# A change to a kernel

A Trainium2 kernel in raw Bass. Each change is traced through the code before it is run; then its result is given, and at the end why.

## The inputs

From the reference program:

~~~python
D_MODEL = 1024
BATCH = 1
SEQ = 512
DEPTH = 2
MEM_LEN = 256
EPS = 1e-6
SSM_HEADS = 16
SSM_HEAD_DIM = 64
D_SSM = SSM_HEADS * SSM_HEAD_DIM
SSM_GROUPS = 4
SSM_STATE = 128
SSM_CONV = 4
SSM_CHUNK = 128
CONV_CH = D_SSM + 2 * SSM_GROUPS * SSM_STATE
MLA_HEADS = 16
QK_NOPE = 64
QK_ROPE = 32
V_DIM = 64
Q_LORA = 384
KV_LORA = 256
D_ATTN = MLA_HEADS * V_DIM
ROPE_THETA = 10000.0
Q_BLOCK = 128
D_MIX = D_SSM + D_ATTN
_O1 = D_SSM
_O2 = _O1 + CONV_CH
_O3 = _O2 + SSM_HEADS
_O4 = _O3 + Q_LORA
_O5 = _O4 + KV_LORA
D_IN = _O5 + QK_ROPE
IN_SPLITS = (_O1, _O2, _O3, _O4, _O5)
MEM_HEADS = 4
MEM_HEAD_DIM = D_MODEL // MEM_HEADS
D_FF = 2816
FFN_CONV = 3
CTX_LEN = 256
GRID_W = 64
N_MIXERS = 3
HEAD_DIM = 64
N_HEADS = D_MODEL // HEAD_DIM
N_KV_HEADS = max(1, N_HEADS // 4)
NA_WIN_H = 8
NA_WIN_W = 16
NA_QCOLS = 16
NA_KCOLS = NA_QCOLS + NA_WIN_W
SWA_RADIUS = 128
D_FF_2 = ((8 * D_MODEL // 3 + 127) // 128) * 128
CONV_W = 3
RMS_EPS = 1e-6
NEG_INF = -1e30
def setup_inputs(seed=0):
    out = dict(first_inputs(seed))
    for name, value in second_inputs(seed + 1).items():
        if name != "x":
            out[name + "_2"] = value
    return out
def setup_inputs(seed=0):
    import zlib
    import numpy as np
    out = dict(_drawn_inputs(seed))
    spreads = {}
    factors = {'ssm_norm': 3.758,
     'q_norm': 4.401,
     'attn_out_norm': 3.351,
     'norm_mem_q': 8.0,
     'norm_mem_kv': 8.0,
     'norm_ffn': 3.464,
     'ffn_conv_b': 3.363,
     'g_attn_2': 8.0,
     'g_ffn_2': 6.501,
     'na_g_q_2': 8.0,
     'na_g_k_2': 8.0,
     'na_rpb_2': 6.698,
     'swa_g_q_2': 8.0,
     'swa_g_k_2': 8.0,
     'swa_sink_2': 8.0,
     'ffn_conv_b_2': 6.983}
    for name, (base, spread) in spreads.items():
        noise = np.random.default_rng([zlib.crc32(name.encode()), seed]).standard_normal(out[name].shape)
        drawn = base * np.exp(spread * noise) if base else spread * noise
        out[name] = jnp.asarray(drawn.astype(out[name].dtype))
    for name, factor in factors.items():
        out[name] = (out[name] * factor).astype(out[name].dtype)
    return out
~~~

## The kernel

This version passes the check below. Parts that the changes do not touch are left out, as marked.

~~~python
from contextlib import ExitStack
import numpy as np
import concourse.bass as bass
from concourse import mybir
F32 = mybir.dt.float32
F32R = mybir.dt.float32r
I32 = mybir.dt.int32
ALU = mybir.AluOpType
ACT = mybir.ActivationFunctionType
AX = mybir.AxisListType
P = 128
SEQ, CTX, DM = 512, 256, 1024
LAYERS = 2
KD = DM // P
QB = SEQ // P
EPS = 1e-6
SSM_HEADS, SSM_DIM, GROUPS, STATE = 16, 64, 4, 128
PER_GROUP = SSM_HEADS // GROUPS
# ... lines 19 to 22 left out
MLA_HEADS, PAIRS = 16, 8
MEM = 256
MEM_HEADS = 4
FF = 2816 // P
FTAPS = 3
HEADS, HD, KV_HEADS = 16, 64, 4
KV_CHUNKS = KV_HEADS * HD // P
GRID_W, WIN_H, WIN_W = 64, 8, 16
# ... lines 31 to 33 left out
TILE = 1024
# ... lines 35 to 60 left out
class Linear:
    def __init__(self, key, tile0, split0, chunk0, n_m, n_k):
        self.tile0, self.split0, self.chunk0, self.n_m, self.n_k = tile0, split0, chunk0, n_m, abs(n_k)
        self.split = key[0] not in WHOLE
        self.per_m = -(-n_k // 8) if n_k else 1
# ... lines 66 to 72 stand in the diff
    for key, n_m, n_k in linears():
        lin = at[key] = Linear(key, tile, split, chunk, n_m, n_k)
# ... lines 75 to 78 left out
        lin.freed = chunk
# ... lines 80 to 105 left out
def build(nc, a_stream, a_x, a_mem, a_ctx, a_pos, a_cols, a_const, a_bias, a_mod, a_out):
    L, n_tiles = place_linears()
    COL, n_cols = columns()
    with ExitStack() as stack:
# ... lines 110 to 124 left out
        sq = sb("sq", [P, 4, SEQ])
# ... lines 126 to 130 left out
        prob, probT = quarters[:, 0:2, :], quarters[:, 2:4, :]
# ... lines 132 to 147 left out
        inv_row = sb("inv_row", [P, P])
# ... lines 149 to 160 left out
        ps = stack.enter_context(nc.psum_tensor("ps", [P, 8, 512], F32))
        psf = ps[:, :, :].rearrange("p b n -> p (b n)")
        def cut(at, *shape, of=arena):
            n = int(np.prod(shape))
            assert at + n <= ARENA
            v = of[:, at:at + n]
            return v if len(shape) == 1 else v.rearrange(
                "p (" + " ".join("abc"[:len(shape)]) + ") -> p " + " ".join("abc"[:len(shape)]),
                **{k: s for k, s in zip("abc", shape)})
# ... lines 170 to 173 left out
        def col(key, i=0):
# ... lines 175 to 179 left out
        w_high, w_rest = cut_parts(18432, 2, TILE), cut_parts(20480, 2, TILE)
# ... lines 181 to 220 left out
        o_high, oc_high, z_high, z_rest = cut_parts(0, KD, SEQ), cut_parts(16384, KD, CTX), cut_parts(4096, KD, SEQ), cut_parts(8192, KD, SEQ)
# ... lines 222 to 238 left out
        S = {}
# ... lines 240 to 255 left out
        def wait(eng, name, value):
            if not isinstance(value, int) or value > 0:
                eng.wait_ge(S[name] if isinstance(name, str) else name, value)
# ... lines 259 to 270 left out
            def __init__(self, n_chunks, width, features, exact=False, bank=4, pooled=False, tail=1, halves=True, turned=None, columns=1, slots=conv, late=False):
                self.i = len(norms)
                self.n, self.w, self.features, self.exact, self.bank = n_chunks, width, features, exact, bank
                self.columns, self.slots = columns, slots
                self.squares = 0 if not columns else n_chunks - 1 if pooled else n_chunks
                self.adds = n_chunks if pooled else max(0, n_chunks - tail - 1) if columns else 0
                self.tail = 0 if pooled else tail
                self.sums = 1 + self.tail if columns else 0
                self.halves = halves
                self.turned = turned
                self.turned0 = sum(m.turned is not None for m in norms)
                self.counted = columns < 2 and not late
                self.normed0 = sum(m.n * m.counted for m in norms)
                self.half0 = sum(m.n for m in norms if m.halves)
                self.sq0 = sum(m.squares for m in norms)
                self.add0 = sum(m.adds for m in norms)
                self.mm0 = sum(m.sums for m in norms)
                self.exact0 = sum(m.exact for m in norms)
                self.done = self.normed0 + n_chunks
                norms.append(self)
# ... lines 291 to 301 left out
            def ready(self, k):
                return [("normed", self.normed0 + k + 1)]
        class Unscaled:
            def __init__(self, n, gain_of, high, rest):
                self.at, self.scaled, self.gain_of, self.high, self.rest = n * KD, n // 2 * 2, gain_of, high, rest
# ... lines 307 to 320 left out
                dve.wait_ge(S["tile_used"], lin.split0 + j + 1)
                dve.tensor_tensor(to(j), ps[:, j, :], rstd[:, :], ALU.mult).then_inc(S[name], 1)
        def squares_act(act, nm, src, ready, chunks=None, before={}):
# ... lines 324 to 335 left out
        def squares_pool(pool, nm, chunks=None):
# ... lines 337 to 344 left out
        def norm_pe(pe, nm, only=None):
            wait(pe, "std_ready", nm.i)
            wait(pe, "var_ready", nm.exact0)
            parts = [(std[:, :nm.w], "sq_added", nm.add0 + nm.adds)] if nm.adds else []
            parts += [(sq[:, k % 4, :nm.w], "sq_ready", nm.sq0 + k + 1) for k in range(nm.adds + bool(nm.adds), nm.n)]
            for n, (part, name, value) in enumerate(parts):
                if only and n not in only:
                    continue
                pe.wait_ge(S[name], value)
                if nm.turned is None:
                    mm = pe.matmul(ps[:, nm.bank, :nm.w], ones, part, start=n == 0, stop=n == len(parts) - 1)
                else:
                    c = nm.columns
                    weights = ones[:, 0:1] if c == 1 else pair_of_ones[:, n, :]
                    for t in range(nm.w // P):
                        at = (n * 4 + t) * c
                        mm = pe.matmul(ps[:, nm.bank, at:at + c], part[:, t * P:(t + 1) * P], weights, start=True, stop=True)
                mm.then_inc(S["norm_mm"], 1)
            assert len(parts) == nm.sums
# ... lines 364 to 416 left out
        def scale_dve(dve, nm, src, gain_of, dst, chunks=None, ready=lambda k: ()):
# ... lines 418 to 491 left out
            wait(act, "tile_used" if turns(lin, i, c) else "tile_half", i * 4 + (lin.split0 + c - 1))
# ... lines 493 to 498 left out
            wait(act, "tile_used", i * 4 + (lin.split0 + c - 1))
# ... lines 500 to 523 left out
        def rests(eng, lin, also=None):
# ... lines 525 to 533 left out
        def highs(act, lin, then={}):
# ... lines 535 to 538 left out
        def three(pe, out, w_h, w_r, x_h, x_r, start, stop):
            pe.matmul(out, w_h, x_h, start=start, stop=False)
            pe.matmul(out, w_h, x_r, start=False, stop=False)
            return pe.matmul(out, w_r, x_h, start=False, stop=stop)
        def banks_of(lin, n_tok=4):
            if lin.n_k:
                return {m % steps(lin): lin.chunk0 + m + 1 for m in range(lin.n_m)}
            return {half * n_tok + tok: lin.chunk0 + half + 1 for half in range(lin.freed - lin.chunk0) for tok in range(n_tok)}
        def twin_pe(pe, lin, nm, rhs, width, m0, after):
            for k in range(KD):
# ... lines 549 to 555 left out
                            pe.wait_ge(S["raw_used"], lin.tile0 + m + 1)
# ... lines 557 to 564 left out
                for m in (m0, m0 + 1):
                    mm = pe.matmul(ps[:, m, :width], w_high[:, (lin.tile0 + m) % 2, block], x_r, start=False, stop=k == KD - 1)
                    if k == 3:
                        mm.then_inc(S["tile_half"], 1)
                    elif k == KD - 1:
                        mm.then_inc(S["tile_used"], 1)
        def unscaled_pe(pe, lin, pre, between, after):
            for n, (m, k0) in enumerate([(0, 0), (1, 0), (0, 4), (1, 4)]):
                t = (lin.tile0 + m) % 2
                if k0 == 0:
                    pe.wait_ge(S["raw_half"], lin.split0 + m + 1)
                    wait(pe, "lin_free", after[m])
                else:
                    pe.wait_ge(S["raw_used"], lin.tile0 + m + 1)
                for k in range(k0, k0 + 4):
                    block = slice(k * P, (k + 1) * P)
                    pe.wait_ge(S["pre_rest"], pre.at + k + 1)
                    mm = three(pe, ps[:, m, :], w_high[:, t, block], w_rest[:, t, block], pre.high[k], pre.rest[k], k == 0, k == KD - 1)
# ... lines 583 to 589 stand in the diff
            def chunk(i, j):
                first = isinstance(i, int) and i == 0 and j == 0
# ... lines 592 to 594 left out
                else:
                    pe.wait_ge(S["lin_free"], lin.chunk0 + i * u + (j + 1 - u))
                for k in range(lin.n_k):
# ... lines 598 to 603 left out
                    if k % 8 == 0 and lin.split:
                        pe.wait_ge(S["raw_half"], i * u + (lin.split0 + j * lin.per_m + k // 8 + 1))
                    elif k % 8 == 4 and lin.split:
                        pe.wait_ge(S["raw_used"], i * u + t + 1)
# ... lines 608 to 617 left out
                    elif k % 8 == 3 and lin.split:
                        mm.then_inc(S["tile_half"], 1)
# ... lines 620 to 625 stand in the diff
                    elif twin and first and j < (4 if pre else 2):
                        if j % 2 == 0:
                            twin_pe(pe, lin, twin, rhs, width, j, after)
# ... lines 629 to 639 left out
        def hooks(**at):
            def hook(i, j, u=4):
                if isinstance(i, int) and f"c{i * u + j}" in at:
                    at[f"c{i * u + j}"]()
            return hook
        def linear_each(eng, lin, op, half=None, tail=False, head=1, ahead=0):
            u = steps(lin)
            def made(i, j):
# ... lines 648 to 666 left out
        def rows_pe(pe, lin, lhs, n_tok, width, ready=lambda k: (), hook={}, after=None, bank=0):
# ... lines 668 to 676 left out
                        pe.wait_ge(S["raw_used"], lin.tile0 + t + 1)
# ... lines 678 to 691 left out
                        mm.then_inc(S["tile_half"], 1)
                mm.then_inc(S["tile_used"], 1)
                if t in hook:
                    hook[t]()
        def rows_act(act, lin, n_tok, width, dst, then={}, bank=0):
# ... lines 697 to 702 left out
                    act.wait_ge(S["tile_used"], lin.split0 + t + 1)
# ... lines 704 to 710 left out
            def __init__(self, n, u0, units):
                self.n, self.u0, self.units = n, u0, units
                self.scores, self.turned = (4 * 512, 5 * 512), (6 * 512, 7 * 512)
                self.prob, self.probT = prob, probT
# ... lines 715 to 724 left out
        def att_pe(pe, A, p, half, par, first, last, fill={}):
# ... lines 726 to 775 left out
        def att_dve(dve, A, p, half, par, first, last, then={}):
# ... lines 777 to 805 left out
        def att_act(act, A, p, half, par, first, last, then={}):
# ... lines 807 to 833 left out
        MLA_UNITS, MEM_UNITS, NA_UNITS, SWA_UNITS = 2 * QB, MEM_HEADS * QB, QB + CTX // P, QB
        per_layer = PAIRS * MLA_UNITS + MEM_UNITS
        U_MLA = [l * per_layer for l in range(LAYERS)]
        U_MEM = [l * per_layer + PAIRS * MLA_UNITS for l in range(LAYERS)]
        U_NA = LAYERS * per_layer
        U_SWA = U_NA + PAIRS * NA_UNITS
# ... lines 840 to 843 left out
        INV_SWA = INV_NA + PAIRS * NA_UNITS
        class MlaUnit:
            def __init__(self, l, p, n):
                self.b, self.a, self.par = n // 2, n % 2, p % 2
                self.u = p * MLA_UNITS + n
                self.at = U_MLA[l] + self.u
                self.head = l * MLA_HEADS + 2 * p + self.a
                self.pair = l * PAIRS + p
                self.w = (self.b + 1) * P
                self.biased = B_MLA[l] + self.u + 1
                self.scores = ps[:, 3 + self.u % 3, 0:self.w]
                self.turned = ps[:, 6 + self.u % 2, 0:self.w]
                self.prob = conv[:, self.u % 4, 0:self.w]
                self.probT = quarters[:, self.u % 4, 0:self.w]
                self.c = slice(self.u % 4, self.u % 4 + 1)
# ... lines 859 to 889 left out
                pool.tensor_tensor(mw_rest[section], ring[:, t % RING, slice(*SECTIONS[section])], mw_high[section].bitcast(F32), ALU.subtract)                    .then_inc(S["raw_used" if section == 2 else "mw_rest"], 1)
# ... lines 891 to 917 left out
                    pe.wait_ge(S["raw_used"], lin.tile0 + 2 * p + 1)
# ... lines 919 to 999 left out
            dve.wait_ge(S["tile_used"], L["z", l].split0 + KD)
# ... lines 1001 to 1064 left out
                    act.wait_ge(S["raw_used"], lin.tile0 + p * 2 + 1)
# ... lines 1066 to 1069 left out
                act.wait_ge(S["raw_used"], lin.tile0 + p * 2 + 2)
# ... lines 1071 to 1238 left out
            def products(g):
                if g >= 2:
                    pe.wait_ge(S["b_evac"], l * GROUPS + g - 1)
                for c in range(QB):
                    cc = slice(c * P, (c + 1) * P)
                    mm = pe.matmul(ps[:, 4 + g % 2, cc], xbc[:, KD + g, cc], xbc[:, KD + GROUPS + g, cc], start=True, stop=True)
                mm.then_inc(S["cb_done"], 1)
# ... lines 1246 to 1372 left out
            def products(*groups):
                for g in groups:
                    dve.wait_ge(S["cb_done"], l * GROUPS + g + 1)
                    dve.tensor_copy(cbm[:, g, :], ps[:, 4 + g % 2, :]).then_inc(S["cb_evac"], 1)
# ... lines 1377 to 1484 left out
        for key in (("up2", 0), ("upc", 0), ("up2", 1)):
            TAPS_AT[key] = at
            at += (FTAPS - 2) * 2 * FF
        def taps_dve(dve, lin, base0, taps0, width, taps, then=None, half=None, head=1):
# ... lines 1489 to 1504 left out
        def up_act(act, lin, key_w, key_b, base_tap, pair0, width, down, then=None, head=1, pre=None):
# ... lines 1506 to 1526 left out
        def up_pool(pool, lin, pair0, width, down, split=True, then=None, head=1, ahead=0):
# ... lines 1528 to 1552 left out
        for key in (("down", 0), ("down", 1), ("down2", 0), ("downc", 0), ("down2", 1)):
# ... lines 1554 to 1556 left out
        def down_pe(pe, key, width, ready, hook={}):
# ... lines 1558 to 1567 left out
                        mm.then_inc(S["tile_half"], 1)
                        pe.wait_ge(S["raw_used"], lin.tile0 + n + 1)
# ... lines 1570 to 1576 left out
                mm.then_inc(S["tile_used"], 1)
                if n in hook:
                    hook[n]()
        def down_tiles(lin, eng, body, used=True):
            for n in range(lin.tiles):
                if used:
                    eng.wait_ge(S["tile_used"], lin.split0 + n + 1)
# ... lines 1584 to 1589 left out
                    act.wait_ge(S["tile_used"], L[key].split0 + n - 1)
# ... lines 1591 to 1597 left out
        def down_act(act, key, pair0, width, then={}, inputs_first=False):
# ... lines 1599 to 1608 left out
        def down_dve(dve, key, to, width, gate=None, then={}, split=False):
            lin = L[key]
            def add(half):
                for m in range(4 * half, 4 * half + 4):
                    if gate is None:
                        ins = dve.tensor_tensor(to[:, m, :], to[:, m, :], ps[:, m, :width], ALU.add)
                    else:
                        ins = dve.scalar_tensor_tensor(out=to[:, m, :], in0=ps[:, m, :width], scalar=gate(m), in1=to[:, m, :],
                                                       op0=ALU.mult, op1=ALU.add)
                    ins.then_inc(S["lin_free"], 1)
            def body(n):
# ... lines 1620 to 1623 left out
                if n % PAIRS_G == PAIRS_G - 1:
                    dve.wait_ge(S["tile_used"], lin.split0 + n + 1)
# ... lines 1626 to 1631 left out
        def down_pool(pool, key, then={}, inputs=None):
# ... lines 1633 to 1639 left out
                    then[n]()
            down_tiles(lin, pool, body, False)
# ... lines 1642 to 1650 stand in the diff
                    then(i, j)
            linear_each(dve, lin, op, half)
# ... lines 1653 to 1710 left out
        MOD_HEAD = 3
# ... lines 1712 to 1735 left out
        def copy_act(act, lin, to, width, func=ACT.Copy, scale=1.0, then={}, skip=0):
# ... lines 1737 to 1745 left out
        O_OUT, O_NA, O_SWA = [l * KD for l in range(LAYERS)], LAYERS * KD, LAYERS * KD + 2 * KD
# ... lines 1747 to 1751 left out
            dve.tensor_tensor(to, of_, top.bitcast(F32), ALU.subtract).then_inc(S["o_rest"], 1)
        def out_tile(n):
            return n // 8 * 4 + n % 4, n % 8 >= 4
        def out_pe(pe, l, hook={}):
            lin = L["out", l]
            wait(pe, "lin_free", lin.chunk0)
            def products(n, k):
                m, scan = out_tile(n)
                t, block = (lin.tile0 + n) % 2, slice(k * P, (k + 1) * P)
                if k == 0:
                    pe.wait_ge(S["raw_half"], lin.split0 + n + 1)
                elif k == 4:
                    pe.wait_ge(S["raw_used"], lin.tile0 + n + 1)
                x_h, x_r = (z_high[:, k, :], z_rest[:, k, :]) if scan else (o_high[:, k, :], h_parts[:, k, :])
                mm = three(pe, ps[:, m % 4, :], w_high[:, t, block], w_rest[:, t, block], x_h, x_r, k == 0, k == KD - 1)
                if k == 3:
                    mm.then_inc(S["tile_half"], 1)
                elif k == KD - 1:
                    mm.then_inc(S["tile_used"], 1)
# ... lines 1771 to 1787 left out
        def out_residual_dve(dve, l, to, tiles, then={}):
# ... lines 1789 to 1791 left out
                dve.wait_ge(S["tile_used"], lin.split0 + n + 1)
                dve.tensor_tensor(ps[:, m % 4, :], ps[:, m % 4, :], scan_row if scan else attn_row, ALU.mult).then_inc(S["out_scaled"], 1)
                dve.wait_ge(S["out_scaled"], l * lin.tiles + n + 1)
                dve.tensor_tensor(to[:, m, :], to[:, m, :], ps[:, m % 4, :], ALU.add).then_inc(S["lin_free" if scan else "part_out"], 1)
# ... lines 1796 to 1842 left out
        N = []
# ... lines 1844 to 1853 left out
        PRE = {("small", 0): Unscaled(0, lambda k: col(("norm_mix", 0), k), *pre_small),
# ... lines 1855 to 1864 left out
        for key in (("qc", 0), ("kc", 0), ("q", 0), ("k", 0), ("q", 1), ("k", 1), ("kc", 1)):
# ... lines 1866 to 1873 left out
        def qk_pe(pe, key, rhs, width, ready=lambda k: (), also=None, after=None, midway=None, finish=True):
            q0 = QK_AT[key]
            def hook(i, j):
# ... lines 1877 to 1890 left out
        def qk_act(act, key, width, scaled, behind_first=None):
            q0 = QK_AT[key]
            scale, bias = (1.0, "hd_eps") if scaled else (1.0 / HD, "eps")
            def op(i, j, m):
                if not (isinstance(i, int) and i == 0):
                    act.wait_ge(S["qsq_mm"], q0 + i * 4 + (j - 3))
                ins = act.activation(sq[:, j, :width], ps[:, L[key].bank + j, :width], ACT.Square)
                if key[1] == 0:
                    ins = act.activation(conv_parts[:, j, :width], ps[:, L[key].bank + j, :width], ACT.Square)
# ... lines 1900 to 1907 left out
        def qk_dve(dve, key, width, dst, gain_of, then=None, half=None):
            q0 = QK_AT[key]
            def op(i, j, m):
                dve.wait_ge(S["lin_free"], L[key].chunk0 + m)
# ... lines 1912 to 1917 left out
                    then(m)
            linear_each(dve, L[key], op, half)
# ... lines 1920 to 1929 stand in the diff
                    for heads in [(0, 1)] if block.w <= 512 else [(0,), (1,)]:
                        self.units.append(Unit(n, block, heads, len(self.units)))
# ... lines 1932 to 1936 left out
                return psf[:, at:at + un.step * len(un.heads)].rearrange("p (a k) -> p a k", a=len(un.heads))[:, :, 0:un.w]
# ... lines 1938 to 1943 stand in the diff
        class Block:
            def __init__(self, p, kv, w, q, k, v, to, view=lambda t: t, add=()):
                self.p, self.kv, self.w, self.q, self.k, self.v, self.to, self.view, self.add = p, kv, w, q, k, v, to, view, add
        class Unit:
            def __init__(self, block, of_, heads, n):
# ... lines 1949 to 1955 stand in the diff
                for lo, hi, key in un.of.k:
                    for i, a in enumerate(un.heads):
                        for at, end in ((lo, hi),) if hi <= 512 or lo >= 512 else ((lo, 512), (512, hi)):
                            mm = pe.matmul(D.scores(n)[:, i, at:end], un.of.q(heads_of(a)), k2[heads_of(a), un.of.kv[a], key + at - lo:key + end - lo],
                                           start=True, stop=True)
                mm.then_inc(S["sc_done"], 1)
            def turn(n):
                pe.wait_ge(S["p_done"], D.u0 + n + 1)
                wait(pe, "pt_ready", D.u0 + n)
# ... lines 1965 to 1969 left out
            def values(n):
# ... lines 1971 to 1974 left out
                pe.wait_ge(S["ri_ready"], D.inv0 + v + 1)
                wait(pe, D.evac, v)
# ... lines 1977 to 1980 left out
                if v in D.value_ready:
                    wait(pe, *D.value_ready[v])
# ... lines 1983 to 1989 stand in the diff
            N = len(D.units)
            for name, value in D.ready:
# ... lines 1992 to 1996 left out
            for n in range(N):
                if n >= 2:
# ... lines 1999 to 2007 stand in the diff
            wait(act, "pt_done", D.u0 + n - 1)
            wait(act, "ri_ready", D.inv0 + un.block - 1)
            for i, a in enumerate(un.heads):
                ins = act.activation(D.cut(D.prob, n)[:, i, :], D.scores(n)[:, i, :], ACT.Exp, bias=top2[:, un.block % 2, a:a + 1],
                                     accum_out=sum2[:, un.block % 2, a:a + 1])
            ins.then_inc(S["p_done"], 1)
        def duo_copy_act(act, D, n):
# ... lines 2015 to 2021 stand in the diff
            dve.tensor_copy(inv_row[:, :], psf[:, INVERSE:INVERSE + P]).then_inc(S["inv_row"], 1)
            dve.wait_ge(S["inv_row"], at)
            dve.wait_ge(S["pv_done"], D.v0 + v + 1)
            dve.tensor_tensor(block.to, block.view(psf[:, VALUES:VALUES + P]), block.view(inv_row[:, :]), ALU.mult).then_inc(S[D.evac], 1)
        def na_blocks():
            out = []
            for p in range(PAIRS):
# ... lines 2029 to 2046 left out
                    con.append(Block(p, (p, p), CTX, q, [(0, CTX, SEQ)], lambda kb, a, cols_of=cols_of: v2[:, QB + kb, cols_of(a)],
                                     hc[:, p, b * P:(b + 1) * P]))
# ... lines 2049 to 2055 stand in the diff
                pool.dma_start(bias_of[p % 2][:, a, :, :], a_bias[2 * p + a]).then_inc(bias_in[p % 2], 16)
        def na_pool(pool):
            pool.wait_ge(S["tile_used"], L["v", 0].split0 + L["v", 0].tiles)
            for half in range(2):
                pool.wait_ge(S["lin_free"], L["v", 0].chunk0 + half + 1)
                cs = slice(half * 512, half * 512 + 512)
                pool.tensor_copy(v2_shifted[0:64, :, cs], v2[64:P, 0:3, cs]).then_inc(S["shifted"], 1)
                pool.tensor_copy(v2_shifted[64:P, :, cs], v2[0:64, 1:4, cs]).then_inc(S["shifted"], 1)
            for p in range(2, PAIRS):
# ... lines 2065 to 2071 stand in the diff
                un = NA.units[n]
                dve.wait_ge(S["sc_done"], U_NA + n + 1)
                for lo, hi, bias in un.of.add:
                    dve.wait_ge(bias_in[un.of.p % 2], 32 * (un.of.p // 2 + 1))
# ... lines 2076 to 2079 left out
                dve.tensor_reduce(top2[:, un.block % 2, un.c], NA.scores(n), AX.X, ALU.max, negate=True).then_inc(S["nm_ready"], 1)
            def inverse(v):
                dve.wait_ge(S["p_done"], U_NA + v + 1)
# ... lines 2083 to 2086 left out
            N = len(NA.units)
# ... lines 2088 to 2099 left out
        def na_act(act):
# ... lines 2101 to 2104 left out
            N = len(NA.units)
            for n in range(N + 1):
                if n < N:
                    duo_exps_act(act, NA, n)
                if n > 0:
                    duo_copy_act(act, NA, n - 1)
# ... lines 2111 to 2122 stand in the diff
        def rope2_pe(pe, m):
            pe.wait_ge(S["lin_free"], L["q", 1].chunk0 + m + 1 if m < KD else L["k", 1].chunk0 + m - KD + 1)
# ... lines 2125 to 2136 left out
        def key_slots(kv):
            own, turned = kv // 2, KV_CHUNKS + kv // 2
# ... lines 2139 to 2165 left out
            return out
        SWA = Duo(U_SWA, INV_SWA, swa_blocks(), swa_prob, swa_probT, "swa_evac",
# ... lines 2168 to 2174 stand in the diff
                un, c = SWA.units[n], SWA.units[n].c
                at, v = 2 * un.of.p, un.block % 2
                dve.wait_ge(S["sc_done"], U_SWA + n + 1)
# ... lines 2178 to 2182 left out
                dve.tensor_reduce(raw2[:, v, c], SWA.scores(n), AX.X, ALU.max, negate=True).then_inc(S["max_raw"], 1)
                dve.wait_ge(S["max_raw"], n + 1)
                dve.tensor_tensor(top2[:, v, c], raw2[:, v, c], nsink[:, at + c.start:at + c.stop], ALU.min).then_inc(S["nm_ready"], 1)
            def inverse(n):
# ... lines 2187 to 2189 left out
                dve.wait_ge(S["p_done"], U_SWA + n + 1)
# ... lines 2191 to 2200 left out
            N, per = len(SWA.units), len(SWA.units) // PAIRS
# ... lines 2202 to 2211 left out
        def swa_act(act):
            def high_of_pair(p):
                o_high_act(act, O_SWA + p, "swa_evac", (p + 1) * SWA_UNITS, o_high[:, p, :], h[:, p, :])
            N, per = len(SWA.units), len(SWA.units) // PAIRS
            for n in range(N + 1):
                if n < N:
                    un = SWA.units[n]
                    duo_exps_act(act, SWA, n)
                    for a in un.heads:
                        ins = act.activation(esink[:, un.block % 2, a:a + 1], cols[:, COL["sink"] + 2 * un.of.p + a:COL["sink"] + 2 * un.of.p + a + 1],
                                             ACT.Exp, bias=top2[:, un.block % 2, a:a + 1])
                    ins.then_inc(S["sink_exp"], 1)
                if n > 0:
# ... lines 2225 to 2231 stand in the diff
            return (lambda k: t[:, k, :]) if w is None else (lambda k: t[:, k, 0:w])
        def pair_of(high_of, rest_of):
            return lambda k: (high_of(k), rest_of(k))
# ... lines 2235 to 2240 left out
        HP, HCP = of(h_parts), of(hc_parts)
# ... lines 2242 to 2244 left out
        def freed(lin):
# ... lines 2246 to 2250 left out
        def gate(l, t, v):
            return lambda m: mod[:, l, t + m, v:v + 1] if isinstance(m, int) else mod[:, l, bass.ds(m + t, 1), v:v + 1]
# ... lines 2253 to 2285 left out
        block = stack.enter_context(nc.Block())
# ... lines 2287 to 2302 left out
        def _(pe):
            pe.wait_ge(S["const_in"], 16)
            for l in range(LAYERS):
                n = N[l]
                mix = pair_of(HP, rest_of(rest_mix))
                if l == 0:
# ... lines 2309 to 2311 left out
                    linear_pe(pe, L["small", l], mix, SEQ, after={m: 0 for m in range(4)}, twin=n["mix"], pre=PRE["small", l],
                              between={1: lambda: spread_pe(pe, n["mix"])})
                else:
# ... lines 2315 to 2317 left out
                    linear_pe(pe, L["small", l], mix, SEQ, after={m: L["down", l - 1].chunk0 + 4 for m in range(4)}, twin=n["mix"],
                              pre=PRE["small", l], between={0: mix_sums, 1: lambda: spread_pe(pe, n["mix"])})
# ... lines 2320 to 2334 left out
                linear_pe(pe, L["up", l], pair_of(HP, rest_of(rest_ffn)), SEQ, after=banks_of(L["mo", l]),
                          twin=n["ffn"], pre=PRE["up", l], between={0: lambda: norm_pe(pe, n["ffn"]), 1: lambda: spread_pe(pe, n["ffn"])})
                hook = mod_down_pe(pe, l)
# ... lines 2338 to 2346 left out
            for l in range(LAYERS):
                n = N2[l]
                v_w = 512 if l == 0 else KV_HEADS * HD
                if l == 0:
# ... lines 2351 to 2357 left out
                    sums = qk_pe(pe, ("q", l), pair_of(HP, lat), SEQ, n["a"].split, after=banks_of(L["kc", l]), midway=(7, sums[1]), finish=False)
                    sums = qk_pe(pe, ("k", l), pair_of(HP, lat), SEQ, after=banks_of(L["q", l]), midway=(7, sums[1]), finish=False)
                    k_free = L["k", l].chunk0
# ... lines 2361 to 2369 stand in the diff
                    linear_pe(pe, L["upc", l], pair_of(HCP, rest_of(rest_ctx)), CTX, n["fc"].split, head=NEXT,
                              after={m: L["down2", l].chunk0 + 4 for m in range(4)},
                              hook=hooks(c9=lambda: norm_pe(pe, N2[1]["a"]), c11=lambda: spread_pe(pe, N2[1]["a"])))
                    down_pe(pe, ("downc", l), CTX, lambda half: N2[1]["a"].ready(KD - 1) if half else [])
                else:
# ... lines 2375 to 2377 left out
                    def context_sums():
                        pe.wait_ge(S["lin_free"], L["downc", 0].freed)
                        norm_pe(pe, n["ac"])
                    sums = qk_pe(pe, ("q", l), pair_of(HP, lat), SEQ, n["a"].split, after={m: L["downc", 0].chunk0 + 4 for m in range(4)},
                                 midway=(6, context_sums), also=rotate(0), finish=False)
                    sums = qk_pe(pe, ("k", l), pair_of(HP, lat), SEQ, after=banks_of(L["q", l]), midway=sums, also=rotate(KD), finish=False)
                    sums = qk_pe(pe, ("kc", l), pair_of(HCP, con), CTX, n["ac"].split, also=rotate(ROT0),
                                 after={m: L["q", l].chunk0 + 4 + L["kc", l].bank + m + 1 for m in range(KV_CHUNKS)}, midway=(7, sums[1]), finish=False)
                    rows_pe(pe, L["vc", l], tokens_of(HCP, con), CTX // P, v_w, hook={0: sums[1]}, after={m: L["k", l].freed for m in range(CTX // P)})
# ... lines 2387 to 2393 stand in the diff
                    down_pe(pe, ("down2", l), SEQ, lambda half: ())
        @block.vector
        def _(dve):
            for l in range(LAYERS):
# ... lines 2398 to 2406 left out
                if l == 0:
                    dve.wait_ge(S["tables_in"], 16)
                    dve.tensor_copy(blocks_r, K("blocks")).then_inc(S["blocks_ready"], 1)
# ... lines 2410 to 2505 left out
        def _(act):
# ... lines 2507 to 2601 left out
            for l in range(LAYERS):
# ... lines 2603 to 2638 left out
                else:
# ... lines 2640 to 2642 left out
                    rows_act(act, L["vc", l], CTX // P, v_w, context_to, {L["vc", l].tiles - 1: lambda: act.wait_ge(S["lin_free"], L["kc", l].freed)})
# ... lines 2644 to 2653 left out
                act.dma_start(a_out[:, k, :], x[:, k, :]).then_inc(S["stored"], 16)
            act.wait_ge(S["stored"], 16 * KD)
# ... lines 2656 to 2662 stand in the diff
            def na_first_bias(i, j):
                if (i, j) == (1, 0):
                    pool.wait_ge(S["lin_free"], L["k", 0].freed)
# ... lines 2666 to 2692 left out
            for key in ("qc", "kc"):
                repeat(pool, KD // 4, lambda i: [head_squares_pool(pool, (key, 0), CTX, i, j) for j in range(4)])
            for key in ("q", "k"):
# ... lines 2696 to 2702 stand in the diff
            up_pool(pool, L["upc", 0], PAIR0["upc", 0], CTX, ("downc", 0), split=False, then=next_pool(pool), head=NEXT)
            down_pool(pool, ("downc", 0), {16: lambda: squares_pool(pool, N2[1]["ac"])}, inputs=CTX)
            def rotate(first):
                return lambda i, j: rope2_pool(pool, first + i * 4 + j - 3) if 0 <= first + i * 4 + j - 3 < ROT0 else None
            rests(pool, L["q", 1], rotate(0))
            rests(pool, L["k", 1], rotate(KD))
            rests(pool, L["kc", 1], rotate(ROT0))
# ... lines 2710 to 2716 stand in the diff
    k, m = w.shape
    nk, nm = k // P, m // P
# ... lines 2719 to 2724 left out
    width = min(512, m)
# ... lines 2726 to 2772 left out
        for key in ("k", "kc"):
            put((key, l), tiles_of(k))
        for key in ("v", "vc"):
# ... lines 2776 to 2795 left out
        for key, name in (("norm_mix", "norm_mix"), ("conv_w", "ssm_conv_w"), ("conv_b", "ssm_conv_b"), ("ssm_norm", "ssm_norm"),
                          ("q_norm", "q_norm"), ("kv_norm", "kv_norm"), ("attn_norm", "attn_out_norm"), ("mq_norm", "norm_mem_q"),
                          ("mkv_norm", "norm_mem_kv"), ("ffn_norm", "norm_ffn"), ("b_mod", "b_mod_2"), ("g_attn", "g_attn_2"),
                          ("g_ffn", "g_ffn_2")):
# ... lines 2800 to 2854 left out
        first = np.clip(col[q] - WIN_W // 2, 0, GRID_W - WIN_W)[:, None]
# ... lines 2856 to 2885 left out
~~~

## The check

Each version is built for the chip and then run in the instruction-level simulator with its race detector on. The run must end, and the outputs must be finite and agree with the reference within bounds. A version can fail by a data race, a semaphore race, a deadlock, NaN or inf, wrong values, a read of memory that it has not written, or a refusal by the build. The simulator fills memory that was never written with NaN and refuses most reads of bytes that still belong to an earlier tile. The race detector takes semaphore waits and drains, with what follows from them, as order. Queue order serves between TensorE's matmuls and transposes, except in the row-tile case below; on another engine it does not order a compute instruction's write after an earlier compute instruction's read, whatever the distance. It also counts as data races, when nothing orders them, two engines on one PSUM bank and 32-partition quadrant, reads included; two matmuls from different row tiles of one tiling mode into one bank and quadrant; and two Pool instructions in which different Q7 cores both read or both write the same 16 partitions, the cores being counted from each operand's start partition. A wait on an engine's compute instruction covers its earlier compute instructions. Most reads of SBUF or PSUM bytes last written under another tensor's name are refused, padding included.

## Change 1, to the kernel above

~~~diff
--- before.py
+++ after.py
@@ -66,7 +66,7 @@
         self.tiles = n_m * self.per_m if n_k >= 0 else 2 * self.n_k // 2
         self.done = tile0 + self.tiles
         self.pairs = n_k < 0
-        self.bank = KV_CHUNKS if key == ("kc", 1) else 0
+        self.bank = {("kc", 1): KV_CHUNKS, ("o", 0): 4, ("o", 1): 4}.get(key, 0)
         self.used, self.used0 = ("tile_used", split0) if self.split else ("raw_used", tile0)
 def place_linears():
     at, tile, split, chunk = {}, 0, 0, 0
@@ -583,7 +583,7 @@
                 mm.then_inc(S["tile_used" if k0 else "tile_half"], 1)
                 if n in between:
                     between[n]()
-        def linear_pe(pe, lin, rhs, width, ready=lambda k: (), hook=None, midway=None, after=None, finish=True, head=1, twin=None, pre=None, between={}):
+        def linear_pe(pe, lin, rhs, width, ready=lambda k: (), hook=None, midway=None, after=None, finish=True, head=1, twin=None, pre=None, between={}, made=0):
             u = steps(lin)
             if after is None:
                 wait(pe, "lin_free", lin.chunk0)
@@ -620,6 +620,8 @@
             def step(i, js):
                 for j in js:
                     first = isinstance(i, int) and i == 0
+                    if first and j < made:
+                        continue
                     if pre and first and j < 2:
                         if j == 0:
                             unscaled_pe(pe, lin, pre, between, after)
@@ -1642,9 +1644,9 @@
         def residual_dve(dve, lin, to, width, gate=None, then=None, half=None):
             def op(i, j, m):
                 if gate is None:
-                    ins = dve.tensor_tensor(to[:, m, :], to[:, m, :], ps[:, j, :width], ALU.add)
+                    ins = dve.tensor_tensor(to[:, m, :], to[:, m, :], ps[:, lin.bank + j, :width], ALU.add)
                 else:
-                    ins = dve.scalar_tensor_tensor(out=to[:, m, :], in0=ps[:, j, :width], scalar=gate(m), in1=to[:, m, :],
+                    ins = dve.scalar_tensor_tensor(out=to[:, m, :], in0=ps[:, lin.bank + j, :width], scalar=gate(m), in1=to[:, m, :],
                                                    op0=ALU.mult, op1=ALU.add)
                 ins.then_inc(S["lin_free"], 1)
                 if then:
@@ -1920,10 +1922,11 @@
         def by_columns(v, natural):
             dims = dict(g=GRID_W // STRIPE, r=SEQ // GRID_W, c=STRIPE)
             return v.rearrange("p (r g c) -> p r g c" if natural else "p (g r c) -> p r g c", **dims)
-        TURNED, VALUES, INVERSE = 5 * 512, 7 * 512, 4 * 512
+        TURNED, VALUES, INVERSE = 5 * 512, 7 * 512, 7 * 512 + 256
         class Duo:
-            def __init__(self, u0, inv0, blocks, prob, probT, evac, ready, turn_ready, value_ready={}):
+            def __init__(self, u0, inv0, blocks, prob, probT, evac, ready, turn_ready, value_ready={}, last_probT=None):
                 self.u0, self.inv0, self.blocks, self.evac = u0, inv0, blocks, evac
+                self.last_probT = last_probT
                 self.prob, self.probT, self.ready, self.turn_ready, self.value_ready = prob, probT, ready, turn_ready, value_ready
                 self.units = []
                 for n, block in enumerate(blocks):
@@ -1938,6 +1941,8 @@
             def turned(self, n):
                 un = self.units[n]
                 return psf[:, TURNED:TURNED + un.step * len(un.heads)].rearrange("p (a k) -> p a k", a=len(un.heads))[:, :, 0:un.w]
+            def turned_to(self, n):
+                return self.cut(self.last_probT if self.last_probT and n >= len(self.units) - LAST_UNITS else self.probT, n)
             def cut(self, tiles, n):
                 un = self.units[n]
                 return tiles[n % len(tiles)][:, 0:un.step * len(un.heads)].rearrange("p (a k) -> p a k", a=len(un.heads))[:, :, 0:un.w]
@@ -1949,7 +1954,28 @@
                 self.block, self.of, self.heads, self.n, self.w = block, of_, heads, n, of_.w
                 self.step = 512 if len(heads) == 2 else 640
                 self.c = slice(heads[0], heads[-1] + 1)
-        def duo_pe(pe, D):
+        LAST_UNITS = 6
+        def early_output(pe, lin, rhs, ready):
+            def products(m, *chunks):
+                t = lin.tile0 + m
+                for k in chunks:
+                    if k == 0:
+                        pe.wait_ge(S["raw_half"], lin.split0 + m + 1)
+                    elif k == 4:
+                        pe.wait_ge(S["raw_used"], t + 1)
+                    pe.wait_ge(S["o_rest"], ready(k))
+                    block = slice(k * P, (k + 1) * P)
+                    mm = three(pe, ps[:, lin.bank + m, :], w_high[:, t % 2, block], w_rest[:, t % 2, block], *rhs(k), k == 0, k == KD - 1)
+                    if k == 3:
+                        mm.then_inc(S["tile_half"], 1)
+                    elif k == KD - 1:
+                        mm.then_inc(S["tile_used"], 1)
+            def behind():
+                products(1, *range(KD - 1))
+                products(0, KD - 1)
+                products(1, KD - 1)
+            return [lambda: products(0, 0, 1, 2), lambda: products(0, 3, 4, 5), lambda: products(0, 6), behind]
+        def duo_pe(pe, D, fill):
             def scores(n):
                 un = D.units[n]
                 wait(pe, "p_done", D.u0 + n - 1)
@@ -1983,7 +2009,7 @@
                 pe.wait_ge(S["pt_ready"], D.u0 + n + 1)
                 for b in range(block.w // P):
                     for a in range(2):
-                        pT = D.cut(D.probT, n)[:, a, :] if block.w <= 512 else D.cut(D.probT, n - 1 + a)[:, 0, :]
+                        pT = D.turned_to(n)[:, a, :] if block.w <= 512 else D.turned_to(n - 1 + a)[:, 0, :]
                         mm = pe.matmul(psf[heads_of(a), VALUES:VALUES + P], block.v(b, a), pT[:, b * P:(b + 1) * P],
                                        start=b == 0, stop=b == block.w // P - 1)
                 mm.then_inc(S["pv_done"], 1)
@@ -1999,9 +2025,13 @@
                     values(n - 2)
                 if n + 2 < N:
                     scores(n + 2)
+                else:
+                    fill[n - (N - 2)]()
                 turn(n)
             values(N - 2)
+            fill[2]()
             values(N - 1)
+            fill[3]()
         def duo_exps_act(act, D, n):
             un = D.units[n]
             act.wait_ge(S["nm_ready"], D.u0 + n + 1)
@@ -2015,7 +2045,7 @@
             act.wait_ge(S["pt_done"], D.u0 + n + 1)
             if n >= len(D.probT):
                 wait(act, "pv_done", D.v0 + D.units[n - len(D.probT)].block + 1)
-            act.activation(D.cut(D.probT, n), D.turned(n), ACT.Copy).then_inc(S["pt_ready"], 1)
+            act.activation(D.turned_to(n), D.turned(n), ACT.Copy).then_inc(S["pt_ready"], 1)
         def duo_out_dve(dve, D, v):
             block, at = D.blocks[v], D.inv0 - INV_NA + v + 1
             dve.wait_ge(S["inv_spread"], at)
@@ -2049,7 +2079,8 @@
                 out += [lat[0], lat[3]] + con + [lat[1], lat[2]] if p == 0 else [lat[0], lat[3], lat[1], lat[2]] + con
             return out
         NA = Duo(U_NA, INV_NA, na_blocks(), na_prob, na_probT, "na_evac", [("lin_free", L["v", 0].chunk0 + 1)],
-                 [("lin_free", L["v", 0].freed)], {4: ("shifted", 4)})
+                 [("lin_free", L["v", 0].freed)], {4: ("shifted", 4)},
+                 [sq[:, 2 * s:2 * s + 2, :].rearrange("p a b -> p (a b)") for s in range(2)])
         NA.v0 = U_NA
         def na_bias(pool, p):
             for a in range(2):
@@ -2065,7 +2096,7 @@
                 pool.wait_ge(S["biased"], B_NA + (p - 1) * QB)
                 na_bias(pool, p)
         def na_pe(pe):
-            duo_pe(pe, NA)
+            duo_pe(pe, NA, early_output(pe, L["o", 0], pair_of(of(o_high), HP), lambda k: O_NA + 2 * k + 1))
         def na_dve(dve):
             added = [0]
             def top(n):
@@ -2111,12 +2142,10 @@
                 p, at = divmod(n, NA_UNITS)
                 if p and at in (3, 4) and n < N:
                     high_of_pair(p - 1, at == 4)
-                if n == N - 3:
+                if n == N - LAST_UNITS:
                     first_high(act, L["o", 0])
             high_of_pair(PAIRS - 1, False)
             high_of_pair(PAIRS - 1, True)
-        def na_ready(k):
-            return [("o_rest", O_NA + 2 * k + 1)]
         ROT0 = KD + KV_CHUNKS
         def rope2_chunk(m):
             return q2[:, m, :] if m < KD else k2[:, m - KD, 0:SEQ]
@@ -2168,7 +2197,7 @@
                   [("lin_free", L["vc", 1].freed), ("roped", ROT0), ("k_turned", 2 * KV_CHUNKS)], [("lin_free", L["v", 1].freed)])
         SWA.v0 = U_SWA
         def swa_pe(pe):
-            duo_pe(pe, SWA)
+            duo_pe(pe, SWA, early_output(pe, L["o", 1], pair_of(of(o_high), HP), lambda k: O_SWA + k + 1))
         def swa_dve(dve):
             added = [0]
             def top(n):
@@ -2225,7 +2254,7 @@
                     duo_copy_act(act, SWA, n - 1)
                 if n % per == 3 and n > per:
                     high_of_pair(n // per - 1)
-                if n == N - 3:
+                if n == N - LAST_UNITS:
                     first_high(act, L["o", 1])
             high_of_pair(PAIRS - 1)
         def of(t, w=None):
@@ -2361,9 +2390,9 @@
                     rows_pe(pe, L["v", l], tokens_of(HP, lat), QB, v_w, hook={0: sums[1]}, bank=6,
                             after={6: k_free + 4, 7: k_free + 4, 0: k_free + 5, 1: k_free + 6, **{bank: L["k", l].freed for bank in range(2, 6)}})
                     na_pe(pe)
-                    linear_pe(pe, L["o", l], pair_of(of(o_high), HP), SEQ, na_ready)
+                    linear_pe(pe, L["o", l], pair_of(of(o_high), HP), SEQ, made=2)
                     linear_pe(pe, L["oc", l], pair_of(of(oc_high), HCP), CTX, lambda k: [("o_rest", O_NA + 2 * k + 2)],
-                              hook=hooks(c0=lambda: norm_pe(pe, n["f"])), after=banks_of(L["o", l]))
+                              hook=hooks(c0=lambda: norm_pe(pe, n["f"])), after={m: L["o", l].chunk0 for m in range(4)})
                     linear_pe(pe, L["up2", l], pair_of(HP, rest_of(rest_ffn)), SEQ, n["f"].split, after=banks_of(L["oc", l]))
                     down_pe(pe, ("down2", l), SEQ, lambda half: [("std_ready", n["fc"].i + 1)] if half else [],
                             {6: lambda: norm_pe(pe, n["fc"])})
@@ -2387,7 +2416,7 @@
                     pe.wait_ge(S["rot_sin"], ROT0)
                     rows_pe(pe, L["v", l], tokens_of(HP, lat), QB, v_w, after={4 + m: L["kc", l].freed for m in range(QB)}, bank=4)
                     swa_pe(pe)
-                    linear_pe(pe, L["o", l], pair_of(of(o_high), HP), SEQ, lambda k: [("o_rest", O_SWA + k + 1)])
+                    linear_pe(pe, L["o", l], pair_of(of(o_high), HP), SEQ, made=2)
                     norm_pe(pe, n["f"])
                     spread_pe(pe, n["f"], 3)
                     linear_pe(pe, L["up2", l], pair_of(HP, rest_of(rest_ffn)), SEQ, twin=n["f"])
@@ -2656,7 +2685,7 @@
         @block.gpsimd
         def _(pool):
             def heads_output(l, units):
-                pool.wait_ge(S["pv_done"], units)
+                wait(pool, "pv_done", units)
                 first_rest(pool, L["o", l])
                 f = N2[l]["f"]
                 down_pool(pool, ("o", l), {k: lambda k=k: squares_pool(pool, f, [k]) for k in range(1, f.adds + 1)})
@@ -2696,7 +2725,7 @@
                 rests(pool, L[key, 0], lambda i, j: head_squares_pool(pool, (key, 0), SEQ, i, j))
             rests(pool, L["v", 0], na_first_bias)
             na_pool(pool)
-            heads_output(0, U_NA + PAIRS * NA_UNITS)
+            heads_output(0, U_NA + PAIRS * NA_UNITS - LAST_UNITS)
             rests(pool, L["oc", 0])
             up_pool(pool, L["up2", 0], PAIR0["up2", 0], SEQ, ("down2", 0))
             down_pool(pool, ("down2", 0), {3 + q: lambda q=q: squares_pool(pool, N2[0]["fc"], [2 * q + 1, 2 * q + 2]) for q in range(3)})
@@ -2710,7 +2739,7 @@
             rests(pool, L["vc", 1], rotate(ROT0 + KV_CHUNKS))
             rests(pool, L["v", 1])
             turn_keys_pool(pool)
-            heads_output(1, U_SWA + PAIRS * SWA_UNITS)
+            heads_output(1, 0)
             up_pool(pool, L["up2", 1], PAIR0["up2", 1], SEQ, ("down2", 1))
             down_pool(pool, ("down2", 1))
 def tiles_of(w):
~~~

### Trace

1. Hunks in order.
- `Linear.bank`: `("o",0)` and `("o",1)` get bank 4, so chunks j=0..3 use banks 4..7.
- `linear_pe` gains `made`; `step` skips `j < made` on trip i=0.
- `residual_dve` reads `ps[:, lin.bank + j]`.
- `INVERSE` moves from 2048 (bank 4) to 3840 (bank 7, columns 256..383); `VALUES` = 3584 (bank 7, columns 0..127).
- `Duo.last_probT` and `turned_to`: the last 6 units of NA write transposed probabilities into `sq`.
- `early_output`: four fillers write banks 4 and 5, wait on `raw_half`, `raw_used`, `o_rest`, increment `tile_half`, `tile_used`.
- `values` and `duo_copy_act` use `turned_to`.
- `duo_pe` calls fill[0..3].
- NA gets two views `sq[:, 0:2]`, `sq[:, 2:4]`, each [128, 1024]; SWA gets none.
- `first_high` moves from N-3 to N-6 in both attention streams; `na_ready` is removed.
- PE calls for "o" use `made=2` and no `ready`; `after` of "oc" becomes `L["o"].chunk0`.
- Pool `heads_output` waits `pv_done` at 6 fewer (layer 0) or not at all (layer 1).

2. Filler positions. `NA_UNITS` = 4 + 2 = 6 blocks a pair; printed waits such as `p_done >= U_NA + v + 1` index units by block, so N = 48 and the last 6 units are 42..47, pair 7. The PE order at the end is: n=46: values(44), fill[0], turn(46); n=47: values(45), fill[1], turn(47); values(46), fill[2], values(47), fill[3]. Indices `n - (N-2)` are 0 and 1, in range.

3. Do fillers in bank 4 meet `turned`? `TURNED` = 2560 is bank 5; two heads at step 512 span 2560..3583, banks 5 and 6. fill[0..2] are `products(0, ...)`, bank 4 + 0, which INVERSE has left. The score offset `at` is left out; with `psf[:, at:at + step*heads]` of 1024 columns and two slots it would fill banks 0..3. No other printed access reaches bank 4 in this phase. Its last old user is `rows_pe(L["v"], bank=6 ...)` or `bank=4`, and `duo_pe` has waited `("lin_free", L["v", l].freed)` through `turn_ready`. Closed by that wait.

4. Does bank 5 get overwritten while ACT still copies it? fill[3] starts `products(1, 0)` into bank 5 after values(47), which holds `pe.wait_ge(S["pt_ready"], D.u0 + n + 1)`, the increment of the last `act.activation(D.turned_to(n), D.turned(n), ACT.Copy)`. Ordered. Chunk j=2 of `linear_pe` (bank 6) follows the same wait.

5. Bank 7 now holds both VALUES and INVERSE. PE writers: the values matmuls `psf[heads_of(a), VALUES:VALUES + P]`, and the spread of the inverse, whose lines are left out but which sits inside `values` after `pe.wait_ge(S["ri_ready"], D.inv0 + v + 1)` and `wait(pe, D.evac, v)` by position. DVE side, for block v:
`dve.wait_ge(S["inv_spread"], at)`
`dve.tensor_copy(inv_row[:, :], psf[:, INVERSE:INVERSE + P]).then_inc(S["inv_row"], 1)`
`dve.wait_ge(S["inv_row"], at)`
`dve.wait_ge(S["pv_done"], D.v0 + v + 1)`
The copy waits only on `inv_spread`; the wait on `pv_done` comes after it. It reads all 128 partitions of bank 7.

6. Is that copy ordered against the values matmuls of the same block? The printed PE lines of `values` run: `ri_ready`, `evac >= v`, `value_ready`, `pt_ready >= u0 + n + 1`, then the matmuls into bank 7, then `pv_done`. Nothing is left out between the `pt_ready` wait and the matmuls. For v=0: `wait(pe, evac, 0)` is dropped, the spread increments `inv_spread`, DVE copies bank 7 while PE issues `w/128 × 2` matmuls into bank 7, head 0 on partitions of `heads_of(0)`, head 1 on the rest. For v=20 and v=47 the evac wait covers DVE's work on block v-1 only. None of the printed PE waits names `inv_row`. With INVERSE in bank 4 the two accesses lay in different banks and needed no such wait, and the diff adds none. The separate `pv_done` wait after the copy suggests that `inv_spread` does not already imply the values are complete. Lines 1977 to 1980 and 1965 to 1974 are left out. The Trainium skill, "PSUM — Partial Sum Buffer", states that a TensorE write and a VectorE read of one bank × quadrant collide even at disjoint columns, and that guarding must be by bank, not address. Columns 0..127 written by PE and 256..383 read by DVE share bank 7 and all four quadrants: an unordered pair, from block 0 of NA onward.

7. Do the written-bits in bank 7 corrupt sums? The values group starts with `start=b == 0` per head, on separate partition halves. The spread precedes the group of its block and follows the finished group before it, so no open group loses its bits. A clear of bits leaves the inverse data intact. The bank 4 group stays open over turn(46), turn(47) and values, which touch banks 5..7 only. No wrong sum here.

8. Can fill[0] block the turn that its inputs need? For NA it waits `raw_half >= split0 + 1` and `o_rest >= O_NA + 1, +3, +5`. `high_of_pair(p - 1)` is issued at n = 6p+3 and 6p+4, so k=0..2 are long done; fill[2] needs k=6, issued at n=45 and 46. `first_high` is issued at n=42. Pool's `first_rest` waits `pv_done >= U_NA + 42`, given by values(41), earlier on PE. k=7 is needed only in `behind`, after values(47). For SWA, per = 4, N = 32, `first_high` at n=26, pair 6 is issued at n=31 after the copy of unit 30, needed by fill[2] after values(30). The k=4 wait on `raw_used` depends on Pool lines left out. No cycle among the printed waits.

9. `sq` as destination. Units 42..47 alternate slots 0 and 1. The reuse guard is `pv_done >= v0 + units[n - len(D.probT)].block + 1`; it suffices if `len(na_probT)` is 2 or less, and that definition is left out. Earlier PE reads of `sq` by head norms precede the attention waits. `sq` may differ in dtype from `na_probT`: `v2` and `sb`'s default are left out, so a float32r/float32 pairing in the values matmul cannot be checked. Later Pool `squares_pool` calls hang on `down_pool` hooks whose waits are left out.

10. Removed `na_ready`: `behind` waits `o_rest` for every k up to 7 on PE, before `linear_pe` continues at j=2. Covered. `wait(pe, "lin_free", lin.chunk0)` remains. Chunk j=3 writes bank 7 while DVE's last multiply reads VALUES; in SWA `o_rest` for k=7 descends from the high part of pair 7, which waits on the evac semaphore (`"swa_evac", (p + 1) * SWA_UNITS`), so there that read is finished.

11. "oc" writes banks 0..3 with `after = L["o"].chunk0`; "o" no longer occupies them, and the score readers finished before `p_done` of the last unit, which turn(47) waited on. `norm_pe(n["f"])` bank choice is left out; it waits on squares of all "o" chunks, which follow the residual reads.

12. Weighing. The pair in step 6, DVE's copy of `psf[:, INVERSE:INVERSE + P]` against PE's matmuls into `VALUES` in bank 7, has no ordering wait among the printed lines and arises at the first NA block on every schedule, ahead of all filler code. A build refusal over the `sq` dtype (step 9) would come earlier but has no printed support. The forecast is a PSUM bank conflict reported as a data race.

Verdict before the run: it fails with a data race (chance of passing: 17 in 100).

### Result

The version failed with a data race.

~~~text
PsumBankConflict: PSUM bank conflict (core 0): DVE READ(ps) and the earlier PE WRITE(ps) both use PSUM bank 7, partitions 0-31, and nothing orders them: the earlier instruction is PE instruction #10012 and engine DVE is only synchronized with PE instructions through #10005.
Prior Instruction I-10306 :  PE Matmult out=[dt.float32@ps_set+3584:[[4096, 64], [1, 128]]] in=[dt.float32@arena_set+20864:[[23040, 128], [1, 128]], dt.float32@arena_set+15360:[[23040, 128], [1, 64]]] start_tensor_calc=False stop_tensor_calc=True tile_size=(128, 64) tile_position=(0, 0) 
Current Instruction I-21309 : DVE TensorCopy wait:S[inv_spread]>=1 out=[dt.float32@inv_row_set:[[128, 128], [1, 128]]] in=[dt.float32@ps_set+3840:[[4096, 128], [1, 128]]]  update:S[inv_row]++1
~~~

## Trying a fix

Steps 5 and 6 found it. The DVE `TensorCopy` at `ps_set+3840` is the copy from `INVERSE`; it waits only on `inv_spread`, so it is ordered through PE #10005. PE #10012 writes `VALUES` at 3584, in the same bank 7. The copy needs the `pv_done` wait in front of it.

~~~diff
--- before.py
+++ after.py
@@ -2050,7 +2050,7 @@
             block, at = D.blocks[v], D.inv0 - INV_NA + v + 1
             dve.wait_ge(S["inv_spread"], at)
+            dve.wait_ge(S["pv_done"], D.v0 + v + 1)
             dve.tensor_copy(inv_row[:, :], psf[:, INVERSE:INVERSE + P]).then_inc(S["inv_row"], 1)
             dve.wait_ge(S["inv_row"], at)
-            dve.wait_ge(S["pv_done"], D.v0 + v + 1)
             dve.tensor_tensor(block.to, block.view(psf[:, VALUES:VALUES + P]), block.view(inv_row[:, :]), ALU.mult).then_inc(S[D.evac], 1)
         def na_blocks():
~~~

With `pv_done` awaited first, the copy follows every value matmul of its block, and the next block's bank 7 writes likely all follow the `D.evac` wait. No count changes, and DVE already waited for `pv_done` before its multiply, so a deadlock would need a left-out wait on this copy. Both NA and SWA share the helper. The remaining risk is a fault hidden until now in the fillers, the `sq` slots or the handover to the output projection. Chance of passing: 70 in 100.

The patched version passed the check.

The run confirms that awaiting `pv_done` before the copy cures the bank 7 fault, and that nothing it hid fails in the simulator; the patched version was not run on a chip. It gives up the overlap of DVE's copy with its own block's values matmuls, and keeps the rest of the change. The `D.evac` cover for the next block's writes rests on left-out lines. The fillers and the `sq` slots ran only together, so no hunk is proven alone.

## Why change 1 failed

The rule is in the message and in the Trainium skill, "PSUM — Partial Sum Buffer": two engines must be kept apart by bank and quadrant, whatever the addresses. The same copy and matmuls stand in the passing kernel, protected only by `INVERSE` lying in bank 4. A chip would be harmed when they overlap: that page reports a collision error, status 1004, and mostly wrong data for the reader (not run on a chip).

The trace in hindsight. Step 6 decided it, with the right pair, bank and block. It inferred that `inv_spread` precedes the values matmuls, with the spread's lines left out; the message's order of the two PE instructions agrees with that.

Step 8 guessed "per = 4, N = 32": `SWA_UNITS` counts blocks, blocks wider than 512 split into two units, and `swa_blocks` is left out. The step of 640 makes 6 and 48 likely. Steps 3, 7, 10 and 11 also rested on left-out lines.

The dtype doubt of step 9 is settled: the kernel built, and the patched version passed with NA's `sq` views in place. The filling of banks 4 and 5 and the new `after` of "oc" ran in it too, without a fault.

To carry over. When a PSUM region is moved into spare columns of a bank already in use, list every other engine's access to that bank and quadrant, and for each pair find an order that takes effect before the later access, not after it. Disjoint columns give no protection.
